# A change to a kernel

A Trainium2 kernel in raw Bass. Each change is traced through the code before it is run; then its result is given, and at the end why.

## The inputs

From the reference program:

~~~python
D_MODEL = 1024
BATCH = 1
SEQ = 256
DEPTH = 2
PLE_DIM = 256
EPS = 1e-6
N_ATTN_HEADS = 8
N_BUCKETS = 32
MAX_DISTANCE = 128
SC_WIDTH = D_MODEL // 2
CONV_WIDTH = 3
SWA_HEADS = N_ATTN_HEADS
SWA_KV_HEADS = 2
SWA_HEAD_DIM = (D_MODEL // 2) // SWA_HEADS
SWA_WINDOW = 128
SWA_BLOCK = 128
SWA_Q_WIDTH = SWA_HEADS * SWA_HEAD_DIM
SWA_KV_WIDTH = SWA_KV_HEADS * SWA_HEAD_DIM
D_IN_EVEN = 3 * SC_WIDTH + SWA_Q_WIDTH + 2 * SWA_KV_WIDTH
MOBA_HEADS = N_ATTN_HEADS
MOBA_HEAD_DIM = D_MODEL // MOBA_HEADS
MOBA_BLOCK = 256
MOBA_TOPK = 3
MOBA_Q_CHUNK = 32
D_FF = ((8 * D_MODEL // 3 + 127) // 128) * 128
N_EXPERTS = 8
TOP_K = 2
D_FF_EXPERT = 7 * D_MODEL // 2
N_EVEN = (DEPTH + 1) // 2
N_ODD = DEPTH // 2
kernel_name = "hybrid_conv_swa_moba_moe_trunk"
_drawn_inputs = setup_inputs
def setup_inputs(seed: int = 0) -> dict:
    key = jax.random.key(seed)
    ks = iter(jax.random.split(key, 40))
    f32 = jnp.float32
    def dense(shape, fan_in):
        return jax.random.normal(next(ks), shape, f32) * (fan_in ** -0.5)
    def gain(shape):
        return 1.0 + 0.05 * jax.random.normal(next(ks), shape, f32)
    return {
        "x": jax.random.normal(next(ks), (BATCH, SEQ, D_MODEL), f32),
        "p": jax.random.normal(next(ks), (DEPTH, BATCH, SEQ, PLE_DIM), f32),
        "rel_bias": 0.5 * jax.random.normal(next(ks), (N_BUCKETS, N_ATTN_HEADS), f32),
        "final_norm": gain((D_MODEL,)),
        "e_norm_mix": gain((N_EVEN, D_MODEL)),
        "e_w_in": dense((N_EVEN, D_MODEL, D_IN_EVEN), D_MODEL),
        "e_conv_w": dense((N_EVEN, CONV_WIDTH, SC_WIDTH), CONV_WIDTH),
        "e_sinks": 0.5 * jax.random.normal(next(ks), (N_EVEN, SWA_HEADS), f32),
        "e_w_out": dense((N_EVEN, SC_WIDTH + SWA_Q_WIDTH, D_MODEL), SC_WIDTH + SWA_Q_WIDTH),
        "e_norm_ffn": gain((N_EVEN, D_MODEL)),
        "e_ffn_gate": dense((N_EVEN, D_MODEL, D_FF), D_MODEL),
        "e_ffn_up": dense((N_EVEN, D_MODEL, D_FF), D_MODEL),
        "e_ffn_down": dense((N_EVEN, D_FF, D_MODEL), D_FF),
        "e_norm_ple": gain((N_EVEN, D_MODEL)),
        "e_ple_gate": dense((N_EVEN, D_MODEL, D_MODEL), D_MODEL),
        "e_ple_proj": dense((N_EVEN, PLE_DIM, D_MODEL), PLE_DIM),
        "o_norm_mix": gain((N_ODD, D_MODEL)),
        "o_w_qkv": dense((N_ODD, D_MODEL, 3 * D_MODEL), D_MODEL),
        "o_w_o": dense((N_ODD, D_MODEL, D_MODEL), D_MODEL),
        "o_norm_ffn": gain((N_ODD, D_MODEL)),
        "o_router": dense((N_ODD, D_MODEL, N_EXPERTS), D_MODEL),
        "o_exp_gate": dense((N_ODD, N_EXPERTS, D_MODEL, D_FF_EXPERT), D_MODEL),
        "o_exp_up": dense((N_ODD, N_EXPERTS, D_MODEL, D_FF_EXPERT), D_MODEL),
        "o_exp_down": dense((N_ODD, N_EXPERTS, D_FF_EXPERT, D_MODEL), D_FF_EXPERT),
        "o_norm_ple": gain((N_ODD, D_MODEL)),
        "o_ple_gate": dense((N_ODD, D_MODEL, D_MODEL), D_MODEL),
        "o_ple_proj": dense((N_ODD, PLE_DIM, D_MODEL), PLE_DIM),
    }
def setup_inputs(seed=0):
    import zlib
    import numpy as np
    out = dict(_drawn_inputs(seed))
    spreads = {}
    factors = {'e_sinks': 4.742, 'o_norm_ple': 66.872, 'e_norm_ple': 3.262, 'o_norm_mix': 2.96}
    for name, (base, spread) in spreads.items():
        noise = np.random.default_rng([zlib.crc32(name.encode()), seed]).standard_normal(out[name].shape)
        drawn = base * np.exp(spread * noise) if base else spread * noise
        out[name] = jnp.asarray(drawn.astype(out[name].dtype))
    for name, factor in factors.items():
        out[name] = (out[name] * factor).astype(out[name].dtype)
    return out
~~~

## The kernel

This version passes the check below. Parts that the changes do not touch are left out, as marked.

~~~python
from contextlib import ExitStack
import numpy as np
import concourse.bass as bass
from concourse import mybir
F32 = mybir.dt.float32
F32R = mybir.dt.float32r
I32 = mybir.dt.int32
U32 = mybir.dt.uint32
ALU = mybir.AluOpType
ACT = mybir.ActivationFunctionType
AX = mybir.AxisListType.X
P = 128
SEQ, D, HEADS, BUCKETS, PLE = 256, 1024, 8, 32, 256
TT = SEQ // P
KC = D // P
EPS = 1e-6
HALF = 512
MASKED = -1e30
DIAGS = 3 * P
SC = D // 2
SWA_D, SWA_KV, SWA_WINDOW = 64, 2, 128
# ... lines 22 to 33 left out
SMALL = P // 2
# ... lines 35 to 69 left out
def shape_constants():
# ... lines 71 to 80 left out
    dist = np.arange(DIAGS) - (P - 1)
# ... lines 82 to 84 left out
    oh = np.zeros((BUCKETS + 1, 2, DIAGS), np.float32)
    for layer, reach in ((0, SWA_WINDOW), (1, SEQ)):
# ... lines 87 to 90 left out
    return c, oh.reshape(BUCKETS + 1, 2 * DIAGS)
def trunk(nc, x, p, rel_bias, final_norm, e_norm_mix, e_w_in, e_conv_w, e_sinks, e_w_out,
# ... lines 93 to 97 left out
    diag_dram = nc.dram_tensor("diag_scratch", (HEADS, 2 * DIAGS), F32, kind="Internal").ap()
# ... lines 99 to 101 left out
    with ExitStack() as ctx:
# ... lines 103 to 115 left out
        m_hi = sb("m_hi", [P, KC, SEQ], F32R)
# ... lines 117 to 130 left out
        bias = sb("bias", [P, HEADS, DIAGS])
# ... lines 132 to 135 left out
        scores = sb("scores", [P, 4, DIAGS])
        score, probT = scores[:, 0:2], scores[:, 2:4]
        stat = sb("stat", [P, 2, 5, TT])
        diag = probT[0:HEADS].rearrange("p b n -> p (b n)")
# ... lines 140 to 174 left out
        hidT_hi = m_hi.rearrange("p a (b s) -> p (a b) s", s=P)[:, 0:2 * PARTS]
# ... lines 176 to 181 left out
        ffn_hi = [m_hi[:, 4 * i:4 * i + 4] for i in range(2)]
# ... lines 183 to 206 left out
        before = cst[:, C_BEFORE:C_EIDX].rearrange("p (e f) -> p e f", e=E)
# ... lines 208 to 233 left out
        bank = [banks[i // 2][:, i % 2 * HALF:(i % 2 + 1) * HALF] for i in range(8)]
# ... lines 235 to 247 left out
        diag_stored = sem("diag_stored")
# ... lines 249 to 261 left out
        probs_ready, probT_ready, probT_made = sem("probs_ready"), sem("probT_ready"), sem("probT_made")
        oT_ready, oT_hi_made, oT_lo_made = sem("oT_ready"), sem("oT_hi_made"), sem("oT_lo_made")
# ... lines 264 to 286 left out
        sum_ready = sem("sum_ready")
        h_weighted, early_out, late_out = sem("h_weighted"), sem("early_out"), sem("late_out")
        tied = sem("tied")
        gates_made, proj_ready = sem("gates_made"), sem("proj_ready")
        block = ctx.enter_context(nc.Block())
        def last_duo(eng):
            eng.wait_ge(count_ready, 1)
            return eng.value_load(job_int[0:1, LAST_AT:LAST_AT + 1], min_val=DUOS - 1, max_val=MOST - 1)
        def tile_at(i, j=None, b=None):
            n = MOE_T - SKIP + i
            if j is not None:
                n = n + DUO_TILES * j
            return n if b is None else n + STEP_TILES * b
        def wide_tiles(j=None):
            return OPEN_WIDE if j is None else WIDE_AT
        def wide_no(w, j=None, b=None):
            n = MOE_T + w
            if j is not None:
                n = n + STEP_WIDE * BLOCKS * j
            return n if b is None else n + STEP_WIDE * b
        def wide_size(w):
            return UP if w < 16 else TILE if w % 4 < 3 else TILE // 2
        def landed(i, j=None, b=None):
            slot = RING[i % len(RING)]
            r = len(range(slot, MOE_T, RAW)) if slot < RAW else 0
            r = r + i // len(RING) - SKIP // len(RING)
            if j is not None:
                r = r + (DUO_TILES // len(RING)) * j
            if b is not None:
                r = r + (STEP_TILES // len(RING)) * b
            return tile_loaded[slot], 16 * r + 16
        def chunk_of(q, c0=0):
            first = c0 + q // 2 * 2 * P
            return slice(first + q % 2, first + 2 * P, 2) if q < PARTS - 1 else slice(first, first + P)
        def steps_done(j, b):
            return 0 if j is None else BLOCKS * j + b
        def by_group(tile, regrouped):
            if regrouped:
                v = tile.rearrange("p (k j g d) -> p g k j d", k=4, j=4, g=SWA_KV)
            else:
                v = tile.rearrange("p (k g j d) -> p g k j d", k=4, g=SWA_KV, j=4)
# ... lines 328 to 335 stand in the diff
            return [] if hd >= HEADS - 2 else [i + 2] if hd % 2 else [i, i + 1]
        QUARTERS = [(half, t) for half in range(2) for t in range(TT)]
        BANKS = [2 * t + half for half, t in QUARTERS]
        TURN_BANKS = {0: (4, 5, 6, 7), 1: (4, 5, 6, 7), 2: (4, 6, 5, 7), 3: (4, 6, 5, 7), 4: (4, 5, 6, 7), 5: (2, 3, 0, 1)}
        def wait_sum(eng, done, b, n):
            eng.wait_ge(*((tile_used, n + 1) if b == 3 else (sum_ready, 3 * done + (b if done == 4 else BANKS.index(b)) + 1)))
        @block.sync
        def _(sp):
            def load(n, src):
                if n >= RAW:
                    sp.wait_ge(lo_made, n - RAW + 1)
                place_tile(n % RAW, src)
            def place_tile(slot, src):
                sp.dma_start(ring[slot][:, 0:src.shape[1] * src.shape[2]].rearrange("p (c n) -> p c n", c=src.shape[1]), src)\
                  .then_inc(tile_loaded[slot], 16)
            def cols_of(w, c0, n, k0=0, k=KC):
                return w[k0 * P:(k0 + k) * P, c0:c0 + n].rearrange("(c p) n -> p c n", p=P)
            def rows_of(w, pair):
                return w[pair * 2 * P:(pair + 1) * 2 * P, :].rearrange("(c p) n -> p c n", p=P)
            for t in range(TT):
                sp.dma_start(h[:, t], x[0, t * P:(t + 1) * P, :]).then_inc(x_loaded[t], 16)
            w_in = e_w_in[0]
            for i in range(2):
                load(Q0_T + i, cols_of(w_in, 3 * SC, HALF, 4 * i, 4))
            load(KV_T, cols_of(w_in, 4 * SC, 2 * P))
            for i in range(2):
                for part, first in enumerate((SC, 2 * SC, 0)):
                    load(CONV_T + 3 * i + part, cols_of(w_in, first + i * 2 * P, 2 * P))
            for i in range(4):
                load(OUT0_T + i, rows_of(e_w_out[0], i))
            gate_v = e_ffn_gate[0].rearrange("(c p) n -> p c n", p=P)
            up_v = e_ffn_up[0].rearrange("(c p) n -> p c n", p=P)
            down_v = e_ffn_down[0].rearrange("(i c p) n -> i p c n", p=P, c=2)
            for i, (w, c) in enumerate(((gate_v, 0), (gate_v, 4), (up_v, 0), (up_v, 4))):
                load(FFN_T + i, w[:, c:c + 4, 0:HALF])
            for b in range(1, FFN_BLOCKS):
                n = FFN_T + 6 * b - 2
                for i, (w, c) in enumerate(((gate_v, 0), (gate_v, 4), (up_v, 0), (up_v, 4))):
                    load(n + i, w[:, c:c + 4, b * HALF:(b + 1) * HALF])
                for i in range(2):
                    load(n + 4 + i, down_v[2 * b - 2 + i])
# ... lines 377 to 410 left out
            def load_part(src, i, j, b):
                slot_free(i, j, b)
                place_tile(RING[i % len(RING)], src)
# ... lines 414 to 468 left out
            for b in range(4):
                t, half = b // 2, b % 2
                cols = slice(half * HALF, (half + 1) * HALF)
# ... lines 472 to 475 left out
        def _(pool):
            def load_bias(layer):
                for col, n in ((0, 2 * P), (2 * P, P)):
                    pool.dma_start(bias[:, :, col:col + n],
                                   bass.AP(tensor=diag_dram.tensor, offset=layer * DIAGS,
                                           ap=[[1, P], [2 * DIAGS, HEADS], [1, n]])).then_inc(bias_loaded[layer], 16)
# ... lines 482 to 499 left out
            def sum_experts(*pairs):
                for n in (4, 2, 1):
                    for src, dst in pairs:
                        lead = (slice(None),) * (len(src.shape) - 1)
                        to = src[lead + (slice(0, n),)] if n > 1 else dst
                        ins = pool.tensor_tensor(to, src[lead + (slice(0, n),)], src[lead + (slice(n, 2 * n),)], ALU.add)
# ... lines 506 to 509 left out
            def fill_slots():
# ... lines 511 to 524 left out
                link(pool.tensor_tensor(sums[:, 0, :, 2:], sums[:, 0, :, 2:],
                                        slot_room[:, 2:].unsqueeze(1).broadcast_to((P, TT, EXTRA)), ALU.subtract))
# ... lines 527 to 533 left out
            def find_rows():
                link(pool.tensor_tensor(spill, pos1, room.unsqueeze(1).broadcast_to((P, TT, E)), ALU.subtract))
# ... lines 536 to 544 left out
                link(pool.tensor_tensor(lift, lift, room, ALU.subtract))
                link(pool.tensor_tensor(lift, lift, base, ALU.subtract))
# ... lines 547 to 607 left out
        def _(act):
# ... lines 609 to 612 left out
            def split(n, at=None, rounds=None, size=TILE):
# ... lines 614 to 616 left out
                act.activation(w_hi[:, at % HI, 0:size], raw[:, at % RAW, 0:size], ACT.Copy).then_inc(hi_made, 1)
# ... lines 618 to 622 left out
            def square(i, q):
                half, t = QUARTERS[q] if i else (q % 2, q // 2)
                act.wait_ge(*((h_ready, 4 * (i - 1) + q + 1) if i else (x_loaded[t], 16)))
                at = slice(half * HALF, (half + 1) * HALF)
                act.activation(xn[:, t, at], h[:, t, at], ACT.Square, scale=(2 * D) ** -0.5,
                               accum_out=ssq[:, half, t:t + 1]).then_inc(squares_made, 1)
            def highs(i, half):
                for g in range(2 * half, 2 * half + 2):
                    act.wait_ge(xT_ready, 4 * i + g + 1)
                    if i == 4:
                        act.activation(x_hi[:, 2 * g:2 * g + 2, :], bank[TURN_BANKS[i][g]][:, :].rearrange("p (k t) -> p k t", k=2),
                                       ACT.Copy).then_inc(x_hi_made, 2)
                        continue
                    for k in range(2 * g, 2 * g + 2):
                        act.activation(x_hi[:, k, :], bank[TURN_BANKS[i][g]][:, (k % 2) * SEQ:(k % 2 + 1) * SEQ], ACT.Copy,
                                       scale=gainT[:, k, i:i + 1]).then_inc(x_hi_made, 1)
            def norm(i, between):
                if i == 0:
                    for q in range(4):
                        square(i, q)
                    for l in range(2):
                        act.wait_ge(diag_ready, l + 1)
                        act.activation(diag[:, l * DIAGS:(l + 1) * DIAGS], bank[2 + l][0:HEADS, 0:DIAGS], ACT.Copy).then_inc(diag_copied, 1)
                    between()
                    act.wait_ge(gainT_made, 1)
                    highs(i, 0)
                    highs(i, 1)
                    return
                for half in range(2):
                    highs(i, half)
                    square(i, 2 * half)
                    square(i, 2 * half + 1)
                    if half == 0 and i != 4:
                        between()
            def row_of_rstd(use):
                act.wait_ge(rrow_ready, use)
                act.activation(rrow[:, :], bank[7][:, 0:SEQ], ACT.Copy).then_inc(rrow_made, 1)
            def attention(layer, lead, extra, late=lambda hd: None):
                first = layer * HEADS
                def exponentials(hd):
                    a = first + hd
                    s, st = score[:, a % 2], stat[:, a % 2]
                    act.wait_ge(negmax_ready, a + 1)
                    act.activation(s[:, 0:P], s[:, 0:P], ACT.Exp, bias=st[:, 1, 0:1], accum_out=st[:, 2, 0:1])
                    if layer == 0:
                        act.activation(st[:, 3, :], st[:, 1, :], ACT.Exp, bias=sink[:, hd:hd + 1])
# ... lines 669 to 677 stand in the diff
                exponentials(1)
                if layer == 0:
                    lead()
                for hd in range(HEADS):
                    extra(hd)
                    if layer == 1 and hd % 2 and hd + 1 < HEADS:
                        exponentials(hd + 1)
                    if hd:
                        output(hd - 1)
                    act.wait_ge(probT_ready, first + hd + 1)
                    if hd == 0:
                        act.wait_ge(diag_stored, 16)
                    act.activation(probT[:, hd % 2], bank[6][:, 0:DIAGS], ACT.Copy).then_inc(probT_made, 1)
                    late(hd)
                    if hd + 2 < HEADS and (layer == 0 or hd % 2):
                        exponentials(hd + 2)
                output(HEADS - 1)
            def split_q(n):
                act.wait_ge(tile_loaded[n], 16)
                for dst, src in zip(by_group(w_hi[:, n], True), by_group(raw[:, n], False)):
                    ins = act.activation(dst, src, ACT.Copy)
                ins.then_inc(hi_made, 1)
            norm(0, lambda: split_q(0))
            split_q(1)
            split(KV_T)
            split(KV_T + 1)
            step(Q0_T)
            act.wait_ge(tile_used, Q0_T + 2)
            for j in range(4):
                act.activation(q0T[:, j], bank[j][:, 0:SEQ], ACT.Copy).then_inc(q0_made, 1)
            split(Q0_T + 1 + HI)
            act.wait_ge(tile_used, KV_T + 1)
            act.activation(k0T, bank[4][:, 0:SEQ], ACT.Copy).then_inc(kv0_made, 1)
            act.activation(v0T, bank[4][:, SEQ:2 * SEQ], ACT.Copy).then_inc(kv0_made, 1)
            split(KV_T + HI)
            act.wait_ge(taps_ready, 1)
            act.activation(conv_w[:, :], bank[1][:, 0:12], ACT.Copy).then_inc(taps_made, 1)
            for l in range(2):
                act.wait_ge(pT_ready, l + 1)
                act.activation(p_hi[:, l], bank[6 + l][:, :].rearrange("p (c t) -> p c t", c=2), ACT.Copy).then_inc(p_hi_made, 1)
            act.wait_ge(vT_ready, 1)
            for r in range(2):
                act.activation(v0[:, :, :, r].rearrange("p t g d -> p (t g) d"),
                               bank[5][:, 0:SEQ].rearrange("p (u d) -> p u d", d=SWA_D), ACT.Copy).then_inc(v0_made, 1)
            act.wait_ge(r_weighted, 1)
            act.activation(r_hi, r_raw[:, :, :], ACT.Copy).then_inc(r_hi_made, 1)
            def conv_copy(n):
                act.wait_ge(tile_used, CONV_T + n + 1)
                i, part = n // 3, n % 3
                if part == 0:
                    if i:
                        act.wait_ge(conv_made, 1)
                    act.activation(c_sb, bank[(3 * i) % 4][:, :].rearrange("p (j t) -> p j t", j=2), ACT.Copy).then_inc(c_made, 1)
            def conv_rest(n):
                i, part = n // 3, n % 3
                if part == 2:
                    act.wait_ge(conv_made, i + 1)
                    act.activation(m_hi[:, 2 * i:2 * i + 2], conv_a, ACT.Copy).then_inc(conv_hi_made, 1)
# ... lines 736 to 766 left out
            def ffn_turned(b, parity, banks, cols=HALF):
                for t in range(TT):
                    act.wait_ge(hid_turned, TT * b + t + 1)
                    act.activation(ffn_hi[parity][:, 0:cols // P, t * P:(t + 1) * P],
                                   bank[banks[t]][:, 0:cols].rearrange("p (c t) -> p c t", t=P), ACT.Copy).then_inc(hid_hi_made, 1)
# ... lines 772 to 795 left out
            def sigmoid(b, cols=slice(0, HALF)):
# ... lines 797 to 802 left out
            def last_square(k, b, cols, to):
                act.wait_ge(h_ready, 4 * 5 + k)
                at = slice(b % 2 * HALF + cols.start, b % 2 * HALF + cols.stop)
                act.activation(xn[:, b // 2, at], h[:, b // 2, at], ACT.Square, scale=(2 * D) ** -0.5,
                               accum_out=ssq[:, to, b // 2:b // 2 + 1]).then_inc(squares_made, 1)
            def early_half(half):
                cols = slice(half * HALF, (half + 1) * HALF)
                act.wait_ge(h_weighted, half + 1)
                act.wait_ge(rstd_made, 7)
                act.activation(xn[:, 0, cols], hg[:, 0, cols], ACT.Copy, scale=rstd[:, 0:1]).then_inc(early_out, 1)
            def last_gate(n):
                whole, parts = slice(0, HALF), (slice(0, HALF // 2), slice(HALF // 2, HALF))
# ... lines 815 to 843 left out
            def qkv_tile(i):
# ... lines 845 to 849 left out
                if part == 1:
                    act.activation(q1T[:, 2 * pair:2 * pair + 2], bank[i % 4][:, :].rearrange("p (j t) -> p j t", j=2),
                                   ACT.Copy).then_inc(q1_made, 1)
                if part == 2:
                    for t in range(TT):
                        act.activation(v1[:, t, pair * 2 * P:(pair + 1) * 2 * P], bank[i % 4][:, t * SEQ:(t + 1) * SEQ], ACT.Copy,
# ... lines 856 to 869 left out
            act.activation(logitT, bank[0][0:2 * EXPERTS, 0:SEQ], ACT.Copy).then_inc(logitT_made, 1)
            act.wait_ge(rstd_made, 5)
            for t in range(TT):
                act.activation(xn[:, t], h[:, t], ACT.Copy, scale=rstd[:, t:t + 1]).then_inc(rows_scaled, 1)
# ... lines 874 to 879 left out
            def projected(b):
                act.wait_ge(*((tile_used, PROJ1_T + 1) if b == 3 else (proj_ready, b + 1)))
                act.activation(proj1[:, b], bank[b][:, :], ACT.Copy).then_inc(proj_made, 1)
            def gathered(half, j=None):
                act.wait_ge(gather_ready, half + 1 if j is None else 3 * j + (half + 1))
                src = bank[half + (4 if j is None else 0)]
                for k in range(4 * half, 4 * half + 4):
                    ins = act.activation(xw_hi[:, k], src[:, k % 4 * P:(k % 4 + 1) * P], ACT.Copy,
                                         scale=gainT[:, k, 4:5])
                ins.then_inc(xg_hi_made, 1)
            def gathered_small(j=None):
                act.wait_ge(gather_ready, 3 if j is None else 3 * j + 3)
                src = bank[6 if j is None else 5]
                for k in range(KC):
                    ins = act.activation(x_small[:, k, :], src[:, k * SMALL:(k + 1) * SMALL], ACT.Copy,
# ... lines 895 to 898 left out
            def split_wide(w, j, b):
# ... lines 900 to 902 left out
                act.activation(w_hi[:, (MOE_T + w) % HI, 0:size], ring[RING[i % len(RING)]][:, 0:size], ACT.Copy).then_inc(hi_made, 1)
# ... lines 904 to 909 left out
            def turned_wide(j, b):
                for g in range(2):
                    act.wait_ge(hidT_ready, 2 * steps_done(j, b) + (g + 1))
                    act.activation(hidT_hi[:, g * PARTS:(g + 1) * PARTS], turned(2 * g if j is None else g), ACT.Copy).then_inc(hidT_hi_made, 1)
            def silu_small(at=2):
                act.activation(in_halves(hid_s), halves_of(at), ACT.Silu).then_inc(s_silu_made, 1)
            def turned_small(s):
                act.wait_ge(s_turned, s)
                act.activation(hidT_s, turned(2), ACT.Copy).then_inc(s_hidT_made, 1)
            def y_wide(j, used_no):
                act.wait_ge(y_stored, 48 * j + 32)
                act.wait_ge(tile_used, used_no + 1)
                for half in range(2):
                    act.activation(y_sb[:, half * HALF:(half + 1) * HALF], bank[6 + half], ACT.Copy).then_inc(y_made, 1)
            def second_part(j, b, turn_next=False, placing=False):
# ... lines 925 to 933 left out
                if placing:
                    act.wait_ge(pickT_ready, 1)
                    act.activation(place, bank[0], ACT.Copy).then_inc(place_made, 1)
# ... lines 937 to 996 left out
            def gate_high(i):
                at = RING[i]
                act.wait_ge(tile_loaded[at], 16 * (len(range(at, MOE_T, RAW)) + (DUO_TILES // len(RING)) * nj) + 16)
                act.activation(w_hi[:, (GATE1_T + i) % HI], ring[at], ACT.Copy).then_inc(hi_made, 1)
# ... lines 1001 to 1010 left out
        def _(pe):
            def three(dst, stat_hl, mov_hl, start, stop, tick=None):
                for i, (a, b) in enumerate(PASSES):
                    mm = pe.matmul(dst, stat_hl[a], mov_hl[b], start=start and i == 0, stop=stop and i == 2)
# ... lines 1015 to 1020 left out
            XHL, MHL = (x_hi, x_lo), (m_hi, m_lo)
            ALL = slice(None)
# ... lines 1023 to 1028 left out
            def up_tile(n, b, slot=None, norm=None, between=None):
                wait_tile(n)
                w = w_tile(n if slot is None else slot, 2 * P)
                def part(f, ks, start):
                    for k in ks:
                        dst = bank[b][:, f * SEQ:(f + 1) * SEQ]
                        for i, (s, m) in enumerate(PASSES):
                            mm = pe.matmul(dst, both(w, ALL, k, slice(f * P, (f + 1) * P))[s], both(XHL, ALL, k)[m],
                                           start=start and (k, i) == (0, 0), stop=(k, i) == (KC - 1, 2), skip_group_check=True)
# ... lines 1038 to 1045 left out
                def with_high(ks):
                    for k in ks:
                        pe.wait_ge(x_hi_made, KC * norm + k + 1)
                        for f in range(2):
                            for s in (1, 0):
                                pe.matmul(bank[b][:, f * SEQ:(f + 1) * SEQ], w[s][:, k, f * P:(f + 1) * P], x_hi[:, k],
                                          start=(k, f, s) == (0, 0, 1), stop=False, skip_group_check=True)
                def with_low(ks):
                    for k in ks:
                        wait_chunks(norm, k)
                        for f in range(2):
                            mm = pe.matmul(bank[b][:, f * SEQ:(f + 1) * SEQ], w[0][:, k, f * P:(f + 1) * P], x_lo[:, k],
                                           start=False, stop=k == KC - 1, skip_group_check=True)
# ... lines 1059 to 1063 left out
                with_low(range(KC // 2, KC)).then_inc(tile_used, 1)
            def token_tile(n, b, first, cols, tick):
                w = w_tile(n, 2 * P)
                for t in range(TT):
                    for k in range(KC):
                        three(bank[b][:, t * cols:(t + 1) * cols], both(XHL, ALL, k, slice(t * P, (t + 1) * P)),
                              both(w, ALL, k, slice(first, first + cols)), k == 0, k == KC - 1,
                              tick if (t, k) == (TT - 1, KC - 1) else None)
            def down_tile(n, a, c0, b0, start, stop, slot=None, last=False, chunks=(0, 1), before=None, banks=BANKS):
                wait_tile(n)
                w = w_tile(n if slot is None else slot, D)
                for pos, b in enumerate(banks):
                    t, half = b // 2, b % 2
                    if before is not None and pos in before:
                        before[pos]()
                    for kk in chunks:
                        three(bank[b0 + b][:, :], both(a, ALL, c0 + kk, slice(t * P, (t + 1) * P)),
                              both(w, ALL, kk, slice(half * HALF, (half + 1) * HALF)),
                              start and kk == 0, stop and kk == 1,
                              None if kk == 0 else tile_used if b == 3 else sum_ready if last else None)
            def turn_x(i, half):
                for g in range(2 * half, 2 * half + 2):
                    pe.wait_ge(*((h_ready, 4 * (i - 1) + 2 * half + 2) if i else (xn_ready, 2 * half + 2)))
                    for k in range(2 * g, 2 * g + 2):
                        for t in range(TT):
                            at = k % 2 * SEQ + t * P
                            mm = pe.transpose(bank[TURN_BANKS[i][g]][:, at:at + P], (h if i else xn)[:, t, k * P:(k + 1) * P], ident)
                    mm.then_inc(xT_ready, 1)
            def row_of_rstd(use):
                pe.wait_ge(rdiag_made, 2 * use)
                pe.matmul(bank[7][:, 0:SEQ], cst[:, C_ONES:C_ONES + P], rdiag, start=True, stop=True)\
                    .then_inc(rrow_ready, 1)
            def attention(layer, qT_of, kT_of, v_of, lead, extra, out_tile):
                def scores(hd):
                    a = layer * HEADS + hd
                    b = bank[4 + a % 2]
                    if hd >= 2:
                        pe.wait_ge(negmax_ready, a - 1)
                    if layer == 1:
                        pe.wait_ge(q1_made, hd // 2 + 1)
                        pe.wait_ge(k1_made, hd // 2 + 1)
# ... lines 1105 to 1112 stand in the diff
                    if hd:
                        pe.wait_ge(oT_lo_made, a)
                    o = bank[7][:, 0:SEQ]
                    v, pT = v_of(hd), probT[:, hd % 2]
                    pe.matmul(o[:, 0:P], v[0], pT[:, 0:P], start=True, stop=True)
                    pe.matmul(o[:, P:SEQ], v[0], pT[:, P:2 * P], start=True, stop=False)
                    pe.matmul(o[:, P:SEQ], v[1], pT[:, 2 * P:DIAGS], start=False, stop=True).then_inc(oT_ready, 1)
                if layer == 1:
                    lead()
                scores(0)
                scores(1)
                if layer == 0:
                    lead()
                for hd in range(HEADS):
                    a = layer * HEADS + hd
                    extra(hd)
                    if layer == 1 and hd % 2 and hd + 1 < HEADS:
                        scores(hd + 1)
                    if hd:
                        output(hd - 1)
                    pe.wait_ge(probs_ready, a + 1)
                    for c in range(3):
                        mm = pe.transpose(bank[6][:, c * P:(c + 1) * P], score[:, a % 2, c * P:(c + 1) * P], ident)
                    mm.then_inc(probT_ready, 1)
                    if hd + 2 < HEADS and (layer == 0 or hd % 2):
                        scores(hd + 2)
                if layer == 0:
                    out_tile(3, (0,), BANKS[:2])
                    output(HEADS - 1)
                    out_tile(3, (0,), BANKS[2:])
                else:
                    out_tile(2)
                    output(HEADS - 1)
                    out_tile(3, (0,))
                out_tile(3, (1,))
            pe.wait_ge(memsets_done, 1)
            for i in range(24):
                pe.matmul(bank[1][:, 0:P], zeros_r[:, :], zeros_r[:, :], start=True, stop=True)
            pe.wait_ge(diag_in_loaded, 48)
            for l in range(2):
                pe.matmul(bank[2 + l][0:HEADS, 0:DIAGS], rel[:, :], oh[:, l * DIAGS:(l + 1) * DIAGS],
# ... lines 1154 to 1181 left out
            for k in range(KC):
                three(bank[4][:, 0:SEQ], both(w, ALL, k, slice(0, P)), both(XHL, ALL, k), k == 0, k == KC - 1)
            for k in range(KC):
                three(bank[4][:, SEQ:2 * SEQ], both(w, ALL, k, slice(P, 2 * P)), both(XHL, ALL, k), k == 0, k == KC - 1,
                      tile_used if k == KC - 1 else None)
            def group(hd):
                return slice(SWA_D * (hd // 4), SWA_D * (hd // 4) + SWA_D)
            def out_tile(i, chunks=(0, 1), banks=BANKS):
                if i < 2:
                    pe.wait_ge(conv_lo_made, i + 1)
                else:
                    pe.wait_ge(oT_lo_made, 4 * i - 6 + 2 * chunks[-1])
# ... lines 1194 to 1231 left out
            def gate_up_pair(n, first, ks, cols, norm=None):
                for part, c in enumerate(ks):
# ... lines 1234 to 1251 left out
                    for t in range(TT):
                        for kk in range(len(c)):
                            if norm is not None and t == 0:
                                wait_chunks(norm, c[kk])
                            three(bank[first + t][:, 0:cols], both(XHL, ALL, c[kk], slice(t * P, (t + 1) * P)), both(w, ALL, kk),
# ... lines 1257 to 1265 left out
            def ffn_down(n, parity, c, first=False, last=False):
                wait_tile(n)
                w = w_tile(n, D)
                for b in BANKS:
                    t, half = b // 2, b % 2
                    for kk in range(2):
                        for i, (s, m) in enumerate(PASSES):
                            mm = pe.matmul(bank[4 + b][:, :], (ffn_hi, ffn_lo)[s][parity][:, c + kk, t * P:(t + 1) * P],
                                           w[m][:, kk, half * HALF:(half + 1) * HALF], start=first and (kk, i) == (0, 0),
                                           stop=last and (kk, i) == (1, 2), skip_group_check=True)
# ... lines 1276 to 1307 left out
            def gate_by_bank(n, at):
                for g in range(2):
                    wait_tile(n + g)
                for b in range(4):
                    t, half = b // 2, b % 2
                    for g in range(2):
                        w = w_tile(at + g, D)
                        for kk in range(2):
                            three(bank[4 + b][:, :], both(XHL, ALL, 4 + 2 * g + kk, slice(t * P, (t + 1) * P)),
                                  both(w, ALL, kk, slice(half * HALF, (half + 1) * HALF)), False, (g, kk) == (1, 1),
# ... lines 1318 to 1358 left out
            def out_tile(i, chunks=(0, 1)):
# ... lines 1360 to 1363 left out
                pe.wait_ge(oT_lo_made, HEADS + 2 * i + 1 + chunks[-1])
# ... lines 1365 to 1392 left out
            def proj(kk, banks):
                wait_tile(PROJ1_T)
                w = w_tile(PROJ1_T, D)
                for b in banks:
                    t, half = b // 2, b % 2
                    three(bank[b][:, :], (p_hi[:, 1, kk, t * P:(t + 1) * P], p_lo[:, 1, kk, t * P:(t + 1) * P]),
                          both(w, ALL, kk, slice(half * HALF, (half + 1) * HALF)), kk == 0, kk == 1,
# ... lines 1400 to 1441 left out
            def scatter_small(j):
                pe.wait_ge(s_y_made, BLOCKS * j + 2)
                for q, (half, t) in enumerate(QUARTERS):
                    if q == 3:
                        turn_x(5, 0)
                    rows = slice(half * SMALL, (half + 1) * SMALL)
# ... lines 1448 to 1486 left out
            def small_up(k, i, j, b, first=4):
                w = raw_tile(i, UP, CUT // 2)
                pe.wait_ge(*landed(i, j, b))
                for f in range(2):
                    for half in range(2):
                        mm = pe.matmul(bank[first + f][half * SMALL:(half + 1) * SMALL, 0:CUT // 2], x_small[:, k, :], w[:, 2 * half + f],
                                       start=k == 0, stop=k == KC - 1, tile_position=(0, half * SMALL), skip_group_check=True)
                mm.then_inc(tile_used, 1)
            def wide_down(k, i, j, b, start=False, stop=False):
# ... lines 1496 to 1498 left out
                def product(half, s, m, begin=False, end=False):
                    for kk in range(2 if k % 4 < 3 else 1):
                        mm = pe.matmul(bank[6 + half], (hidT_hi, hidT_lo)[s][:, c0 + kk, :], parts[m][:, kk, half * HALF:(half + 1) * HALF],
                                       start=begin and kk == 0, stop=end, skip_group_check=True)
# ... lines 1503 to 1515 left out
            def small_down(k, i, j, b):
                w = raw_tile(i, TILE if k % 4 < 3 else TILE // 2, D)
                rows = slice(k // 4 * SMALL, (k // 4 + 1) * SMALL)
                chunks = 2 if k % 4 < 3 else 1
                pe.wait_ge(*landed(i, j, b))
                for kk in range(chunks):
                    for half in range(2):
                        mm = pe.matmul(bank[4][half * SMALL:(half + 1) * SMALL, :], hidT_s[:, 2 * (k % 4) + kk, rows],
                                       w[:, kk, half * HALF:(half + 1) * HALF], start=(k, kk) == (0, 0), stop=(k, kk) == (7, chunks - 1),
                                       tile_position=(0, half * SMALL), skip_group_check=True)
# ... lines 1526 to 1617 left out
        def _(ve):
# ... lines 1619 to 1623 left out
            def split(n, at=None, size=TILE):
# ... lines 1625 to 1628 left out
                ve.tensor_tensor(w_lo[:, at % LO, 0:size], raw[:, at % RAW, 0:size], w_hi[:, at % HI, 0:size], ALU.subtract)\
# ... lines 1630 to 1648 left out
            def lows(i, halves=(0, 1), pairs=(0, 1)):
                for k in [4 * half + c for half in halves for c in range(2 * pairs[0], 2 * pairs[-1] + 2)]:
                    ve.wait_ge(x_hi_made, KC * i + k // 2 * 2 + 2)
                    if i == 4:
                        if k % 2 == 0:
                            ve.tensor_tensor(x_lo[:, k:k + 2, :], bank[TURN_BANKS[i][k // 2]][:, :].rearrange("p (k t) -> p k t", k=2),
                                             x_hi[:, k:k + 2, :], ALU.subtract).then_inc(x_lo_made, 2)
                        continue
                    src = bank[TURN_BANKS[i][k // 2]][:, (k % 2) * SEQ:(k % 2 + 1) * SEQ]
                    ve.scalar_tensor_tensor(out=x_lo[:, k, :], in0=src, scalar=gainT[:, k, i:i + 1], in1=x_hi[:, k, :],
                                            op0=ALU.mult, op1=ALU.subtract).then_inc(x_lo_made, 1)
# ... lines 1660 to 1674 left out
            def last_embed():
                parts = ((0, 0, HALF), (1, 0, HALF), (2, 0, HALF), (3, 0, HALF // 2), (3, HALF // 2, HALF))
                for k, (b, start, stop) in enumerate(parts):
                    t, at = b // 2, slice(b % 2 * HALF + start, b % 2 * HALF + stop)
                    if b == 2:
                        last_root(0)
                    ve.wait_ge(sig_made, 4 + k + 1)
                    ve.tensor_tensor(sig[:, b, start:stop], sig[:, b, start:stop], proj1[:, b, start:stop], ALU.mult).then_inc(gated_made, 1)
                    ve.wait_ge(gated_made, 4 + k + 1)
                    ve.tensor_tensor(h[:, t, at], h[:, t, at], sig[:, b, start:stop], ALU.add).then_inc(h_ready, 1)
                    ve.wait_ge(h_ready, 4 * 5 + k + 1)
                    if t == 0:
                        ve.tensor_tensor(hg[:, t, at], h[:, t, at], gain[:, at], ALU.mult).then_inc(h_weighted, 1)
                last_root(1)
                for half in range(2):
                    at = slice(half * HALF, (half + 1) * HALF)
                    ve.scalar_tensor_tensor(out=xn[:, 1, at], in0=h[:, 1, at], scalar=rstd[:, 1:2], in1=gain[:, at],
                                            op0=ALU.mult, op1=ALU.mult).then_inc(late_out, 1)
            def add_banks(first, done, n, quarters=QUARTERS):
                for half, t in quarters:
                    wait_sum(ve, done, 2 * t + half, n)
                    at, src = h[:, t, half * HALF:(half + 1) * HALF], bank[first + 2 * t + half][:, :]
                    ve.tensor_tensor(at, at, src, ALU.add).then_inc(h_ready, 1)
            def attention(layer, scale, lead, extra, early=lambda hd: None):
                first = layer * HEADS
                def maxima(hd):
                    a = first + hd
                    s, st = score[:, a % 2], stat[:, a % 2]
                    ve.wait_ge(scores_ready, a + 1)
                    if hd == 0:
                        ve.wait_ge(bias_loaded[layer], 32)
                    parts = ((slice(0, DIAGS), scale),) if layer == 0 else \
                        ((slice(0, P), scale[:, 0:1]), (slice(P, DIAGS), scale[:, 1:2]))
                    for cols, factor in parts:
                        ins = ve.scalar_tensor_tensor(out=s[:, cols], in0=bank[4 + a % 2][:, cols], scalar=factor,
                                                      in1=bias[:, hd, ::-1][:, cols], op0=ALU.mult, op1=ALU.add)
                    link(ins)
                    ve.tensor_reduce(st[:, 0, 0:1], s[:, 0:P], AX, ALU.max)
                    link(ve.tensor_reduce(st[:, 0, 1:2], s[:, P:DIAGS], AX, ALU.max))
                    if layer == 0:
                        ve.tensor_scalar(st[:, 1, :], st[:, 0, :], sink[:, hd:hd + 1], -1.0, ALU.max, ALU.mult)\
                            .then_inc(negmax_ready, 1)
# ... lines 1717 to 1725 stand in the diff
                    a = first + hd
                    s, st = score[:, a % 2], stat[:, a % 2]
                    ve.wait_ge(exp_made, a + 1)
                    if layer == 0:
                        link(ve.tensor_tensor(st[:, 2], st[:, 2], st[:, 3], ALU.add))
                    link(ve.reciprocal(st[:, 4], st[:, 2]))
                    ve.tensor_scalar(s[:, 0:P], s[:, 0:P], st[:, 4, 0:1], None, ALU.mult)
                    ve.tensor_scalar(s[:, P:DIAGS], s[:, P:DIAGS], st[:, 4, 1:2], None, ALU.mult).then_inc(probs_ready, 1)
                maxima(0)
                maxima(1)
                if layer == 0:
                    probabilities(0)
                    lead()
                for hd in range(HEADS):
                    if layer == 1:
                        probabilities(hd)
                        if hd % 2 and hd + 1 < HEADS:
                            maxima(hd + 1)
                        extra(hd)
                    early(hd)
                    if layer == 0 and hd + 1 < HEADS:
                        probabilities(hd + 1)
                    if hd:
                        output(hd - 1)
                    if hd + 2 < HEADS and (layer == 0 or hd % 2):
                        maxima(hd + 2)
                    if layer == 0:
                        extra(hd)
                output(HEADS - 1)
            ve.memset(zeros_r[:, :].bitcast(F32), 0.0).then_inc(memsets_done, 1)
            ve.memset(cu[:, :, 0:2], 0.0).then_inc(memsets_done, 1)
            for t in range(TT):
                ve.wait_ge(x_loaded[t], 16)
            def split_q(n):
                ve.wait_ge(hi_made, n + 1)
                for dst, src, hi in zip(by_group(w_lo[:, n], True), by_group(raw[:, n], False), by_group(w_hi[:, n], True)):
                    ins = ve.tensor_tensor(dst, src, hi, ALU.subtract)
                ins.then_inc(lo_made, 1)
            rsqrt(0)
            for half, t in QUARTERS:
                cols = slice(half * HALF, (half + 1) * HALF)
# ... lines 1767 to 1781 left out
            for l in range(2):
                ve.wait_ge(p_hi_made, l + 1)
                ve.tensor_tensor(p_lo[:, l], bank[6 + l][:, :].rearrange("p (c t) -> p c t", c=2), p_hi[:, l],
                                 ALU.subtract).then_inc(p_lo_made, 1)
            ve.wait_ge(r_hi_made, 1)
            ve.tensor_tensor(r_lo, r_raw[:, :, :], r_hi, ALU.subtract).then_inc(r_lo_made, 1)
# ... lines 1788 to 1795 left out
            def conv_tile(n):
# ... lines 1797 to 1799 left out
                if part == 1:
                    ve.wait_ge(c_made, i + 1)
                    link(ve.tensor_tensor(cu[:, 2 * i:2 * i + 2, 2:SEQ + 2], c_sb, ps, ALU.mult))
                    for tap in range(3):
                        for j in range(2):
                            src, w = cu[:, 2 * i + j, tap:tap + SEQ], conv_w[:, 4 * tap + 2 * i + j:4 * tap + 2 * i + j + 1]
                            if tap == 0:
                                ins = ve.tensor_scalar(conv_y[:, j], src, w, None, ALU.mult)
                            else:
                                ins = ve.scalar_tensor_tensor(out=conv_y[:, j], in0=src, scalar=w, in1=conv_y[:, j],
                                                              op0=ALU.mult, op1=ALU.add)
                        link(ins)
                if part == 2:
                    ve.wait_ge(conv_hi_made, i + 1)
                    ve.tensor_tensor(m_lo[:, 2 * i:2 * i + 2], conv_a, m_hi[:, 2 * i:2 * i + 2], ALU.subtract)\
# ... lines 1815 to 1822 left out
            attention(0, SWA_D ** -0.5, lambda: conv_tile(1), beside, conv_out)
# ... lines 1824 to 1839 left out
            def ffn_low(b, parity, banks, cols=HALF):
                for t in range(TT):
                    ve.wait_ge(hid_hi_made, TT * b + t + 1)
                    at = (slice(None), slice(0, cols // P), slice(t * P, (t + 1) * P))
                    ve.tensor_tensor(ffn_lo[parity][at], bank[banks[t]][:, 0:cols].rearrange("p (c t) -> p c t", t=P),
                                     ffn_hi[parity][at], ALU.subtract).then_inc(hid_lo_made, 1)
# ... lines 1846 to 1945 left out
            for t in range(TT):
                ve.tensor_scalar(pick[:, t], iota, pos1[:, t, 0:1], -1.0, ALU.subtract, ALU.is_equal).then_inc(pick_made, 1)
# ... lines 1948 to 1962 left out
            def name_experts():
# ... lines 1964 to 1967 left out
                for t in range(TT):
                    ve.tensor_scalar(pick_s[:, t], iota[:, 0:SMALL], small_pos[:, t:t + 1], -1.0, ALU.subtract, ALU.is_equal)                        .then_inc(pick_made, 1)
# ... lines 1970 to 1988 left out
            def gathered(half, j=None):
                ve.wait_ge(xg_hi_made, half + 1 if j is None else 3 * j + (half + 1))
                src = bank[half + (4 if j is None else 0)]
                for k in range(4 * half, 4 * half + 4):
                    ins = ve.scalar_tensor_tensor(out=xw_lo[:, k], in0=src[:, k % 4 * P:(k % 4 + 1) * P],
                                                  scalar=gainT[:, k, 4:5], in1=xw_hi[:, k], op0=ALU.mult, op1=ALU.subtract)
# ... lines 1995 to 2005 left out
            def lo(w, j=None, b=None):
# ... lines 2007 to 2015 left out
                ve.tensor_tensor(w_lo[:, (MOE_T + w) % LO, 0:size], ring[RING[i % len(RING)]][:, 0:size],
                                 w_hi[:, (MOE_T + w) % HI, 0:size], ALU.subtract).then_inc(lo_made, 1)
# ... lines 2018 to 2023 left out
            def low_wide(g, j, b):
                ve.wait_ge(hidT_hi_made, 2 * steps_done(j, b) + (g + 1))
                at = slice(g * PARTS, (g + 1) * PARTS)
                ve.tensor_tensor(hidT_lo[:, at], turned(2 * g if j is None else g), hidT_hi[:, at], ALU.subtract).then_inc(hidT_lo_made, 1)
# ... lines 2028 to 2106 left out
            def gate_low(i):
                ve.wait_ge(hi_made, wide_no(i, nj) + 1)
                ve.tensor_tensor(w_lo[:, (GATE1_T + i) % LO], ring[RING[i]], w_hi[:, (GATE1_T + i) % HI], ALU.subtract)\
# ... lines 2110 to 2139 left out
~~~

## The check

Each version is built for the chip and then run in the instruction-level simulator with its race detector on. The run must end, and the outputs must be finite and agree with the reference within bounds. A version can fail by a data race, a semaphore race, a deadlock, NaN or inf, wrong values, a read of memory that it has not written, or a refusal by the build. The simulator fills memory that was never written with NaN and refuses most reads of bytes that still belong to an earlier tile.

## Change 1, to the kernel above

~~~diff
--- before.py
+++ after.py
@@ -328,8 +328,7 @@
             return [v[:, g] for g in range(SWA_KV)]
         def head_out(layer, hd, dst):
             if layer == 0:
-                lanes = slice(SWA_D * (hd % 2), SWA_D * (hd % 2) + SWA_D)
-                return dst[lanes, 4 + hd // 2, :], bank[7][lanes, 0:SEQ]
+                return dst[:, 4 + hd // 2, :], bank[7][:, 0:SEQ]
             return dst[:, hd, :], bank[7][:, 0:SEQ]
         def qkv_beside(hd):
             i = 3 * (hd // 2) + 3
@@ -669,9 +668,11 @@
                     act.activation(s[:, P:DIAGS], s[:, P:DIAGS], ACT.Exp, bias=st[:, 1, 1:2],
                                    accum_out=st[:, 2, 1:2]).then_inc(exp_made, 1)
                 def output(hd):
+                    if layer == 0 and hd % 2 == 0:
+                        return
                     act.wait_ge(oT_ready, first + hd + 1)
                     dst, src = head_out(layer, hd, m_hi)
-                    act.activation(dst, src, ACT.Copy).then_inc(oT_hi_made, 1)
+                    act.activation(dst, src, ACT.Copy).then_inc(oT_hi_made, 2 - layer)
                 if layer == 1:
                     lead()
                 exponentials(0)
@@ -1105,8 +1106,26 @@
                     q, k = qT_of(hd), kT_of(hd)
                     pe.matmul(b[:, 0:P], q[:, 0:P], k[:, 0:P], start=True, stop=True)
                     pe.matmul(b[:, P:DIAGS], q[:, P:SEQ], k, start=True, stop=True).then_inc(scores_ready, 1)
+                def output_pair(hd):
+                    pe.wait_ge(probT_made, hd + 2)
+                    if hd:
+                        pe.wait_ge(oT_lo_made, hd)
+                    o = bank[7][:, 0:SEQ]
+                    for dst, t, src, start, stop in ((slice(0, P), 0, slice(0, P), True, True), (slice(P, SEQ), 0, slice(P, 2 * P), True, False),
+                                                     (slice(P, SEQ), 1, slice(2 * P, DIAGS), False, True)):
+                        for r in range(2):
+                            lanes = slice(SWA_D * r, SWA_D * (r + 1))
+                            mm = pe.matmul(o[lanes, dst], v_of(hd + r)[t][:, lanes], probT[:, r, src], start=start, stop=stop,
+                                           tile_position=(0, SWA_D * r), skip_group_check=True)
+                    mm.then_inc(oT_ready, 2)
                 def output(hd):
                     a = layer * HEADS + hd
+                    if layer == 0:
+                        if hd % 2:
+                            output_pair(hd - 1)
+                        else:
+                            pe.wait_ge(probT_made, hd + 1)
+                        return
                     if layer == 1:
                         pe.wait_ge(v1_made, 2 * (hd // 2) + 2)
                     pe.wait_ge(probT_made, a + 1)
@@ -1717,9 +1736,11 @@
                     else:
                         ve.tensor_scalar(st[:, 1, :], st[:, 0, :], -1.0, None, ALU.mult).then_inc(negmax_ready, 1)
                 def output(hd):
+                    if layer == 0 and hd % 2 == 0:
+                        return
                     ve.wait_ge(oT_hi_made, first + hd + 1)
                     dst, src = head_out(layer, hd, m_lo)
-                    ve.tensor_tensor(dst, src, head_out(layer, hd, m_hi)[0], ALU.subtract).then_inc(oT_lo_made, 1)
+                    ve.tensor_tensor(dst, src, head_out(layer, hd, m_hi)[0], ALU.subtract).then_inc(oT_lo_made, 2 - layer)
                 if layer == 1:
                     lead()
                 def probabilities(hd):
~~~

### Trace

1. The diff, hunk by hunk.
 - `head_out`, layer 0: the destination becomes all 128 partitions of chunk `4 + hd // 2`, and the source all partitions of `bank[7]`, 256 columns.
 - ACT `output`: returns for even layer-0 heads. `oT_hi_made` rises by 2 in layer 0 and by 1 in layer 1.
 - PE: new `output_pair(hd)` writes `bank[7]` with six half-width matmuls, waits on `probT_made` and `oT_lo_made`, and raises `oT_ready` by 2. For even layer-0 heads, `output` only waits on `probT_made`.
 - VE `output`: same skip, with `oT_lo_made` rising by 2 in layer 0.

2. Lanes. Before, head 2 went to partitions 0..63 of chunk 5 and head 3 to 64..127 of chunk 5. Now `output_pair(2)` uses r=0 for head 2 with lanes 0..63 and r=1 for head 3 with lanes 64..127. The odd call `head_out(0, 3, m_hi)` gives chunk 4+1=5, all partitions. Heads 0/1 fill chunk 4 and heads 6/7 fill chunk 7. The placement is unchanged.

3. Are the weights right? ACT fills `v0[:, :, :, r]` for both r with the same source, so each group's value block stands twice, in 128 columns. The old product filled 128 output partitions from `v[0]`, and the old reader took either half. Columns 0..63 and 64..127 are thus copies, and `[:, lanes]` takes the copy matching the output lanes. Heads 2k and 2k+1 share group `hd // 4`, and the call uses `v_of(hd + r)` in any case. The layer-0 `v_of` itself is in left-out lines. If it returned a view with r and d as separate dims, `[:, lanes]` would misindex; the printed lines do not show it, so this stays a small open risk.

4. Which probabilities? ACT writes `probT[:, hd % 2]`. With hd even in `output_pair`, r=0 reads slot 0 (head hd) and r=1 reads slot 1 (head hd+1). Columns: query tile 0 uses source 0..127 with t=0; query tile 1 uses 128..255 with t=0, then 256..383 with t=1. That equals the three old matmuls.

5. Accumulation bits in bank 7. For r=0, the start into columns 128..255 clears bits on quadrants 0 and 1; r=1 does so on quadrants 2 and 3. The Trainium skill's PSUM page gives the zero region as the bank times the quadrants written, so r=1's start leaves r=0's group alone. Columns 0..127 are already finished when the second start clears their bits, and only bits are cleared. The third row accumulates in each half. No group is damaged.

6. Are the operands legal? K=128 and M=64, at output partition 0 or 64, with `tile_position=(0, 0)` and `(0, 64)`. The tile column matches the output's start partition, as required. `small_up` issues the same form: output rows `half * SMALL`, position `(0, half * SMALL)`, interleaved starts in one bank. Both tiles here have row position 0, so the warning about different row tiles writing one bank does not apply; different column tiles may share a bank on disjoint partitions. N is 128, within one bank.

7. Does one increment on the last matmul cover r=0? The TensorE page of the Trainium skill says matmuls complete in program order, and that a single increment on the last tile is sound. It covers all six.

8. Counts, first trips.
 - PE hd=1: `output(0)` waits `probT_made` 1, then transposes head 1 into bank 6.
 - ACT hd=1: skips its output, waits `probT_ready` 2, copies, making `probT_made` 2.
 - PE hd=2: `output(1)` calls `output_pair(0)`, waits `probT_made` 2, and `oT_ready` becomes 2.
 - ACT hd=2: `output(1)` waits `oT_ready` 0+1+1=2 and sets `oT_hi_made` to 2. VE waits 2 and sets `oT_lo_made` to 2.
 - PE hd=4: `output_pair(2)` waits `probT_made` 4 and `oT_lo_made` 2, and raises `oT_ready` to 4.
 - Last: `output_pair(6)` waits `probT_made` 8 and `oT_lo_made` 6; all three output counters end at 8.
 Layer 1 starts at 8, where increments are `2 - 1` = 1 and the old waits `first + hd + 1` hold.

9. Do other waiters want an odd value? Layer-0 `out_tile` waits `4 * i - 6 + 2 * chunks[-1]`: 2 or 4 for i=2, 6 or 8 for i=3. All are even, and each is reached at the odd head that reached it before. `out_tile(3, (0,), BANKS[:2])` needs 6, from head 5, whose PE call is in iteration 6. `out_tile(3, (1,))` needs 8, after `output(7)`. No cycle appears.

10. Is a `probT` slot overwritten while the delayed matmul reads it? ACT hd=2 writes slot 0 after `output(1)` waited `oT_ready` 2, so pair 0 is complete. ACT hd=3 skips its output and writes slot 1; the last reader is still pair 0, already waited for. The same holds at 4/5 and 6/7. Layer 1's first copy follows `output(7)`, which waited for 8. This is the access most stretched by the change, and the odd-head wait closes it.

11. Bank 6 reuse: PE's transpose of head hd needs ACT's copy of hd-1. Even argument: `pe.wait_ge(probT_made, hd + 1)`. Odd argument: `output_pair(hd - 1)` waits hd+1. Both match the old `a + 1`.

12. Bank 7 reuse. Pair hd waits `oT_lo_made` hd, which VE raises after its own read, and VE had waited for ACT's read. Pair 0 has no wait, as the old head 0 had none. It now runs in iteration 2, after `probs_ready` 1 and 2 were met; VE raised those after its `p_lo` read of `bank[7]`. Closed by VE's program order and those waits.

13. Waits that vanished with even heads.
 - PE no longer waits for VE's `output(hd - 2)` at odd iterations, but still waits `probs_ready` hd+1, raised after VE's `extra(hd - 2)`. Only that output itself loses its order, and it touches `bank[7]`, guarded in step 12.
 - VE `maxima(hd + 2)` overwrites `score[:, hd % 2]`; it waits `scores_ready`, whose matmuls follow the transposes of head hd on PE. The stat slot is covered by `exp_made`.
 - ACT's lost `oT_ready` wait is followed by `probT_ready`, a later PE instruction.
 Left-out `extra` bodies may contain more waits, but no printed order they could lean on has been weakened.

14. Full-height reads: ACT and VE read partitions 0..127 of `bank[7]`, columns 0..255. The six matmuls write both halves and both column ranges, so nothing is unwritten. ACT writes each `m_hi` chunk before VE reads it under `oT_hi_made`.

15. Weighing. No fault is certain or shown. The riskiest access is the pair's late read of both `probT` slots, closed by ACT's `act.wait_ge(oT_ready, first + hd + 1)` at odd heads. What remains is the unseen shape of `v_of` and the builder's view of column tiling for these operands. The forecast is a pass.

Verdict before the run: it passes the check (chance of passing: 88 in 100).

### Result

The version passed the check. It also gave the right result on a Trainium2 chip.

## Why change 1 passed

A near version failed with a data race:

~~~text
PsumBankConflict: PSUM bank conflict (core 0): PE WRITE(banks3) and the earlier Activation READ(banks3) both use PSUM bank 6, partitions 0-31, and nothing orders them: the earlier instruction is Activation instruction #49 and engine PE is only synchronized with Activation instructions through #47.
Prior Instruction I-2742 : ACT Activation wait:S[diag_stored]>=16 out=[dt.float32@scores_set+768:[[1536, 128], [1, 384]]] in=[dt.float32@banks3_set:[[1024, 128], [1, 384]], 0, 1, 0] func=ActivationFunctionType.Copy  update:S[probT_made]++1
[cut]
~~~

From that version to this one:

~~~diff
--- before.py
+++ after.py
@@ -1124,4 +1124,6 @@
                         if hd % 2:
                             output_pair(hd - 1)
+                        else:
+                            pe.wait_ge(probT_made, hd + 1)
                         return
                     if layer == 1:
~~~

The easiest place to break is bank 6. PE transposes each head's probabilities into `bank[6][:, c * P:(c + 1) * P]`, and ACT copies them out with `act.activation(probT[:, hd % 2], bank[6][:, 0:DIAGS], ACT.Copy).then_inc(probT_made, 1)`. In layer 0 the only printed PE wait for that copy before the next transpose stands inside `output`. In the passing kernel it was `pe.wait_ge(probT_made, a + 1)`, met for every head.

Pairing leaves even heads with no matmul, but their wait must stay. The branch `else: pe.wait_ge(probT_made, hd + 1)` keeps it: at PE's `hd == 1`, `output(0)` waits for 1 before head 1 is transposed. At `hd == 2`, `output_pair(0)` waits for 2.

The near version lacks exactly those two lines. Its message names the ACT copy that waits `diag_stored` and raises `probT_made`, so it is head 0's copy, reading bank 6. PE is synchronized only through ACT #47, and the copy is #49. The PE write is likely head 1's transpose, since the message as printed does not show that instruction. `probs_ready` comes from VE and says nothing about this copy.

The deciding rule is in the message and on the skill's PSUM page: two engines on one bank and quadrant must be ordered.

The trace in hindsight. The forecast was right, and step 11 decided it: the even argument waits `hd + 1`, and the odd one waits `hd + 1` through the pair.
Step 13 is false in "no printed order they could lean on has been weakened": PE at odd iterations lost its wait for `oT_lo_made` of `hd - 1`, as the same step says earlier. That order guarded `bank[7]`, which the even heads' own calls no longer write; the pair writes it later, after its own `oT_lo_made` wait from the second pair on.
Step 15 calls the `probT` slots the riskiest access; the near run broke on bank 6, which step 11 had closed.
The pass settles, for this build and simulator, the doubt of step 3 about `v_of`, whose layer-0 form is left out, and the legality of the tiled operands in step 6. The left-out `extra` bodies of step 13 caused no failure either.

To carry over. When work for two items is merged and the first item's call becomes empty, check each wait that call carried: it may also have guarded a different buffer, here the transpose bank rewritten for the next head.
